# A change to a kernel

A Trainium2 kernel in Tile. Each change is traced through the code before it is run; then its result is given, and at the end why.

## The inputs

From the reference program:

~~~python
D_MODEL = 1024
BATCH = 1
SEQ = 2048
DEPTH = 1
DEC_BATCH = 1
DEC_SEQ = 64
PAST_LEN = 1024
CHUNK = 64
D_POOL = D_MODEL // 2
N_POOL_GROUPS = 4
POOL_GROUP = D_POOL // N_POOL_GROUPS
POOL_WINDOWS = (2, 4, 8, 16)
POOL_BUF = max(POOL_WINDOWS) - 1
D_LSTM = D_MODEL - D_POOL
N_HEADS = 4
HEAD_DIM = D_LSTM // N_HEADS
D_MIX = D_POOL + D_LSTM
D_IN = D_POOL + 4 * D_LSTM + 2 * N_HEADS
D_FF = 2816
CONV_W = 3
CONV_BUF = CONV_W - 1
EPS = 1e-6
kernel_name = 'hymba_pool_mlstm_convffn_stream'
_drawn_inputs = setup_inputs
def setup_inputs(seed: int = 0) -> dict:
    key = jax.random.key(seed)
    ks = jax.random.split(key, 32)
    f32 = jnp.float32
    nrm = lambda k, s, sc: jax.random.normal(k, s, f32) * sc
    b_i = nrm(ks[0], (DEPTH, N_HEADS), 0.1)
    b_f = jnp.linspace(3.0, 6.0, N_HEADS, dtype=f32)[None, :] + nrm(ks[1], (DEPTH, N_HEADS), 0.1)
    return {
        'x_prompt': nrm(ks[2], (BATCH, SEQ, D_MODEL), 1.0),
        'x_sample': nrm(ks[3], (DEC_BATCH, DEC_SEQ, D_MODEL), 1.0),
        'state_pool': nrm(ks[4], (DEPTH, DEC_BATCH, POOL_BUF, D_POOL), 1.0),
        'state_mlstm_C': nrm(ks[5], (DEPTH, DEC_BATCH, N_HEADS, HEAD_DIM, HEAD_DIM), 0.1),
        'state_mlstm_n': nrm(ks[6], (DEPTH, DEC_BATCH, N_HEADS, HEAD_DIM), 0.1),
        'state_mlstm_m': jax.random.uniform(ks[7], (DEPTH, DEC_BATCH, N_HEADS), f32, 0.0, 1.0),
        'state_conv': nrm(ks[8], (DEPTH, DEC_BATCH, CONV_BUF, 2 * D_FF), 1.0),
        'c_prompt': nrm(ks[9], (BATCH, D_MODEL), 1.0),
        'c_sample': nrm(ks[10], (DEC_BATCH, D_MODEL), 1.0),
        'w_ada': nrm(ks[11], (DEPTH, D_MODEL, 6 * D_MODEL), 0.5 * D_MODEL ** -0.5),
        'b_ada': nrm(ks[12], (DEPTH, 6 * D_MODEL), 0.01),
        'g_norm1': 1.0 + nrm(ks[13], (DEPTH, D_MODEL), 0.05),
        'w_in': nrm(ks[14], (DEPTH, D_MODEL, D_IN), D_MODEL ** -0.5),
        'b_gate': jnp.concatenate([b_i, b_f], -1),
        'w_pool': nrm(ks[15], (DEPTH, N_POOL_GROUPS, POOL_GROUP, POOL_GROUP), POOL_GROUP ** -0.5),
        's_pool': 1.0 + nrm(ks[16], (DEPTH, D_POOL), 0.05),
        'g_head': 1.0 + nrm(ks[17], (DEPTH, D_LSTM), 0.05),
        'w_out': nrm(ks[18], (DEPTH, D_MIX, D_MODEL), D_MIX ** -0.5),
        'g_norm2': 1.0 + nrm(ks[19], (DEPTH, D_MODEL), 0.05),
        'w_up': nrm(ks[20], (DEPTH, D_MODEL, 2 * D_FF), D_MODEL ** -0.5),
        'w_conv': nrm(ks[21], (DEPTH, CONV_W, 2 * D_FF), CONV_W ** -0.5),
        'b_conv': nrm(ks[22], (DEPTH, 2 * D_FF), 0.01),
        'w_down': nrm(ks[23], (DEPTH, D_FF, D_MODEL), D_FF ** -0.5),
        'g_final': 1.0 + nrm(ks[24], (D_MODEL,), 0.05),
    }
def setup_inputs(seed=0):
    import zlib
    import numpy as np
    out = dict(_drawn_inputs(seed))
    spreads = {}
    factors = {'state_pool': 3.271,
     'state_mlstm_m': 7.52,
     's_pool': 5.561,
     'g_head': 8.0,
     'b_conv': 34.177,
     'state_conv': 4.354}
    for name, (base, spread) in spreads.items():
        noise = np.random.default_rng([zlib.crc32(name.encode()), seed]).standard_normal(out[name].shape)
        drawn = base * np.exp(spread * noise) if base else spread * noise
        out[name] = __import__('jax').numpy.asarray(drawn.astype(out[name].dtype))
    for name, factor in factors.items():
        out[name] = (out[name] * factor).astype(out[name].dtype)
    return out
~~~

## The kernel

This version passes the check below. Parts that the changes do not touch are left out, as marked.

~~~python
from contextlib import ExitStack
import numpy as np
import concourse.bass as bass
import concourse.tile as tile
from concourse import mybir
from concourse._compat import with_exitstack
F32 = mybir.dt.float32
F32R = mybir.dt.float32r
AF = mybir.ActivationFunctionType
ALU = mybir.AluOpType
PSUM = bass.MemoryType.PSUM
DRAM = bass.MemoryType.DRAM
# ... lines 13 to 50 left out
def tile_layer(ctx: ExitStack, tc: tile.TileContext, xT, vecs, cst, rst, w_mod, w_ada, c_rows, w_qkou, w_v, w_pool,
# ... lines 52 to 54 left out
    cp = ctx.enter_context(tc.tile_pool(name="cp", bufs=1))
    wp = ctx.enter_context(tc.tile_pool(name="wp", bufs=WB))
    large, small, third = [ctx.enter_context(tc.tile_pool(name=nm, bufs=b, space=PSUM))
# ... lines 58 to 63 left out
    dr = ctx.enter_context(tc.tile_pool(name="dr", bufs=1, space=DRAM))
# ... lines 65 to 68 left out
    rctx, actx = ExitStack(), ExitStack()
    fctx = ctx.enter_context(ExitStack())
    sp = rctx.enter_context(tc.tile_pool(name="sp", bufs=5, side="right"))
    gap = rctx.enter_context(tc.tile_pool(name="gap", bufs=1, side="right"))
    gap = gap.tile([P, 56], F32, tag="gap", name="gap")
    mx = rctx.enter_context(tc.tile_pool(name="mx", bufs=KD, side="right"))
    hp = actx.enter_context(tc.tile_pool(name="hp", bufs=KD))
    sm = actx.enter_context(tc.tile_pool(name="sm", bufs=2))
# ... lines 77 to 99 left out
    live = [0]
# ... lines 101 to 103 left out
    x0, c0 = [[t[:, i * GT:(i + 1) * GT] for t in [big(mx.tile([P, 2, TMAX], F32R, tag="mx", name=f"mx{k}"))
                                                  for k in range(4)] for i in range(2)] for _ in range(2)]
# ... lines 106 to 130 left out
        return wp.tile([P, WN], F32, tag="raw", name="raw", bufs=RB)
# ... lines 132 to 182 left out
    for g in range(NG):
# ... lines 184 to 188 left out
        o.segs = [(0, GT, 0)] + ([(GT, TMAX, 1)] if o.last else [])
# ... lines 190 to 192 left out
        for bi, (lo, hi) in enumerate(o.blks):
            for (a, b, s) in o.segs:
# ... lines 195 to 249 left out
        held = None
# ... lines 251 to 287 left out
        u.at = pos[0]
# ... lines 289 to 368 left out
            if at == 4 and not quiet and not spare:
                tick(3)
            if spare and at in (1, 3, 4, 6):
                tick(1)
        for i in (1, 3):
            tick(i)
        for gen in list(bg[2]):
            if next(gen, 0) == 0:
                bg[2].remove(gen)
    def hl_tile(k):
        return hp.tile([P, 2, TMAX], F32R, tag="hl", name=f"hl{k}")
    def mx_tile(k):
        return mx.tile([P, 2, TMAX], F32R, tag="mx", name=f"mx{k}")
    def split(dst, src, w):
        act.activation(dst[:, 0, :w], src, AF.Copy)
        dve.tensor_tensor(out=dst[:, 1, :w], in0=src, in1=dst[:, 0, :w].bitcast(F32), op=ALU.subtract)
    def sq_acc(ssum, src, T, first):
        if first:
            act.activation(ssum[:, :T], src, AF.Square)
        else:
            s = scr()
            act.activation(s[:, :T], src, AF.Square)
            dve.tensor_tensor(out=ssum[:, :T], in0=ssum[:, :T], in1=s[:, :T], op=ALU.add)
    def ssum_tile():
        return sp.tile([P, TMAX], F32, tag="ssum", name="ssum", bufs=1)
    def rstd_cols(sums, o, out):
        ps = m2_ps()
        for ti, (lo, n, s) in enumerate(o.chunks):
            for i, t in enumerate(sums):
                pe.matmul(ps[:n, ti:ti + 1], t[:, lo:lo + n], ones[:, 0:1], start=(i == 0), stop=(i == len(sums) - 1))
        for (a, b, n, s) in o.tsegs:
            dve.tensor_scalar(out=out[:n, a:b], in0=ps[:n, a:b], scalar1=1.0 / D, scalar2=EPS,
                              op0=ALU.mult, op1=ALU.add)
            pool.tensor_tensor(out=out[:n, a:b], in0=out[:n, a:b], in1=half[:n, :b - a], op=ALU.pow)
    def rstd_rows(ssum, o, out, done):
        pt, R = m2_ps(), scr()
        for ti, (lo, n, s) in enumerate(o.chunks):
            c, d = ti % 4 * 32, ti // 4 * P
            pe.matmul(pt[c:c + 32, d:d + n], ones[:, 0:32], ssum[:, lo:lo + n], start=True, stop=True)
        dve.tensor_copy(R[:, :P], pt[:, :P])
        if o.last:
            dve.tensor_copy(R[:32, P:P + TS], pt[:32, P:P + TS])
        yield
        pt = m2_ps()
        pe.transpose(pt[:, :P], R[:, :P], ident)
        if o.last:
            pe.transpose(pt[:TS, P:P + 32], R[:32, P:P + TS], ident[:32, :32])
        pv = pt.rearrange("p (c t) -> p c t", t=32)
        for (a, b, n, s) in o.tsegs:
            dve.tensor_scalar(out=out[:n, a:b], in0=pv[:n, a:b, 0], scalar1=1.0 / D, scalar2=EPS,
                              op0=ALU.mult, op1=ALU.add)
            pool.tensor_tensor(out=out[:n, a:b], in0=out[:n, a:b], in1=half[:n, :b - a], op=ALU.pow)
        done.append(1)
    def bcast(rs, o, box):
        rb = sp.tile([P, TMAX], F32, tag="rb", name="rb", bufs=1)
        dg = scr()
        dh = sp.tile([P, TMAX], F32R, tag="scr", name="dh")
        dl = sp.tile([P, TMAX], F32R, tag="scr", name="dl")
        for (a, b, n, s) in o.tsegs:
            lo = a * P
            w = (b - a) * n
            v = dg[:n, lo:lo + w].rearrange("p (t c) -> p t c", c=n)
            dve.tensor_tensor(out=v, in0=ident[:n, :n].unsqueeze(1).broadcast_to([n, b - a, n]),
                              in1=rs[:n, a:b].unsqueeze(2).broadcast_to([n, b - a, n]), op=ALU.mult)
            act.activation(dh[:n, lo:lo + w], dg[:n, lo:lo + w], AF.Copy)
            dve.tensor_tensor(out=dl[:n, lo:lo + w], in0=dg[:n, lo:lo + w], in1=dh[:n, lo:lo + w].bitcast(F32),
                              op=ALU.subtract)
        yield
        yield
        for (a, b, n, s) in o.tsegs:
            lo = a * P
            w = (b - a) * n
            ps = m2_ps()
            pe.matmul(ps[:, :w], ones_r[:n, :], dh[:n, lo:lo + w], start=True, stop=False)
            pe.matmul(ps[:, :w], ones_r[:n, :], dl[:n, lo:lo + w], start=False, stop=True)
            act.activation(rb[:, lo:lo + w], ps[:, :w], AF.Copy)
        box.append(rb)
        yield
    def modulate(dst, x, k, rb, G, sh, o):
        t = scr()
# ... lines 449 to 454 stand in the diff
    x2d = dr.tile([KD, P, NTOK], F32, tag="x2d", name="x2d")
    h2d = dr.tile([KD, P, FT], F32, tag="h2d", name="h2d")
    Bd = dr.tile([len(BN), 4, P, 2, FH], F32, tag="Bd", name="Bd")
    RS2 = cp.tile([P, NCH], F32, tag="RS2", name="RS2")
    pool.memset(RS2, 0.0)
    RF = cp.tile([P, 6], F32, tag="RF", name="RF")
    pool.memset(RF, 0.0)
    def load_x(k, o):
        x = scr()
        nc.sync.dma_start(out=x[:, :o.T], in_=xT[k, :, o.t0:o.t0 + o.T])
        return x
    def norm_apply(o, box, h):
        xs = [big(hl_tile(k)) for k in range(KD)]
        for k, x in enumerate(xs):
            nc.sync.dma_start(out=x[:, :o.T], in_=xT[k, :, o.t0:o.t0 + o.T])
        yield
        for k, x in enumerate(xs):
            d = hl_tile(k)
            modulate(d, x, k, box[0], G1, sh1, o)
            h.append(d)
            if k != 3:
                yield
    def stat2(o, ssum):
        out = RS2[:, 4 * o.g:4 * o.g + len(o.chunks)]
        for _ in range(12):
            yield
        rstd_cols([ssum], o, out)
        yield
    def outproj(o, mix, between):
        order = [4, 5, 6, 7, 3, 2, 1, 0]
        ssum = None if o.last else ssum_tile()
        now = Urgent(nc.vector)
        nx = [load_x(n, o) for n in (0, 1)]
        for rows in [(0, 1)] + [(n,) for n in range(2, KD)]:
            xs = nx
            Ws = [Row() for _ in rows]
            pss = [[mm_ps() for _ in o.blks] for _ in rows]
            if len(rows) == 1:
                gemm(pss[0], Ws[0], mix, o, order=order, ups=(4,))
            else:
                for W, ps in zip(Ws, pss):
                    gemm(ps, W, mix, o, ks=order[:6], order=order)
                quiet.clear()
                for W, ps in zip(Ws, pss):
                    gemm(ps, W, mix, o, ks=order[6:], order=order, late=1)
            nx = [load_x(rows[-1] + 1, o)] if rows[-1] + 1 < KD else []
            for n, x, ps in zip(rows, xs, pss):
                for (bi, pa, pb, a, b, s) in o.pieces:
                    now.scalar_tensor_tensor(out=x[:, a:b], in0=ps[bi][:, pa:pb], scalar=gt1(n, s), in1=x[:, a:b],
                                             op0=ALU.mult, op1=ALU.add)
                nc.sync.dma_start(out=x2d[n, :, o.t0:o.t0 + o.T], in_=x[:, :o.T])
            if rows[0] == 0:
                between()
                if o.last:
                    ssum = fscr("ssum")
            for n, x in zip(rows, xs):
                sq_acc(ssum, x[:, :o.T], o.T, n == 0)
        if o.last:
            bg[0].append(stat2(o, ssum))
        else:
            side.append(rstd_rows(ssum, o, RS2[:, 4 * o.g:4 * o.g + len(o.chunks)], []))
    fgroups = []
    for g in range(NFG):
        o = Grp()
        o.g, o.t0, o.T = g, g * FT, FT
        o.last = g == NFG - 1
        o.segs = [(0, TP - o.t0, 0), (TP - o.t0, FT, 1)] if o.last else [(0, FT, 0)]
        o.pieces = [(i, max(a, i * FH) - i * FH, min(b, i * FH + FH) - i * FH, max(a, i * FH), min(b, i * FH + FH), s)
                    for i in range(2) for (a, b, s) in o.segs if max(a, i * FH) < min(b, i * FH + FH)]
        fgroups.append(o)
    B = []
    def fscr(dt=F32):
        if dt in ("rb", "ssum"):
            return spare[0].tile([P, FT], F32, tag=dt, name=dt)
        return spare[0].tile([P, FT], dt, tag="fscr", name="fscr", bufs=4)
    spare = []
    class Sums:
        def __init__(self):
            self.tiles = {}
        def make(self, nm, j):
# ... lines 535 to 619 left out
        after = dict(B11=[(b11, b12, b11)], B22=[(b12, b22, b12), (b22, b22, b11)], T1=[(b21, b21, b22)])
# ... lines 621 to 670 left out
    if True:
        a1 = actx.enter_context(tc.tile_pool(name="a1", bufs=1))
        a2 = actx.enter_context(tc.tile_pool(name="a2", bufs=2))
# ... lines 674 to 903 left out
        ET = mybir.EngineType
# ... lines 905 to 964 left out
        def gate_rows(o, gt, cols):
# ... lines 966 to 997 left out
            for (a, b, s) in o.segs:
# ... lines 999 to 1066 left out
        def lstm(o, hd, qko, va, cols, mix):
# ... lines 1068 to 1071 left out
            at = a2.tile([P, TMAX], F32, tag="at", name="at")
# ... lines 1073 to 1145 left out
            sf = sm.tile([P, 5], F32, tag="sf", name="sf")
            for (a, b, n, s) in o.tsegs:
                den = nd[:n, a:b, 128]
                dve.tensor_tensor(out=sf[:n, a:b], in0=den, in1=den, op=ALU.mult)
                dve.tensor_tensor(out=sf[:n, a:b], in0=sf[:n, a:b], in1=CL[:n, a:b, 2, hd], op=ALU.max)
                dve.scalar_tensor_tensor(out=sf[:n, a:b], in0=sf[:n, a:b], scalar=EPS, in1=sq[:n, a:b],
                                         op0=ALU.mult, op1=ALU.add)
                pool.tensor_tensor(out=sf[:n, a:b], in0=sf[:n, a:b], in1=half[:n, :b - a], op=ALU.pow)
                hs = nd[:n, a:b, 0:128]
                dve.tensor_tensor(out=hs, in0=hs, in1=sf[:n, a:b].unsqueeze(2).broadcast_to([n, b - a, P]),
                                  op=ALU.mult)
            def end():
                hp = scr()
                for (a, b, n, s) in o.tsegs:
                    lo, w = a * P, (b - a) * n
                    ph = m2_ps() if o.last else mm_ps()
                    for ti in range(a, b):
                        c0 = (ti - a) * n
                        pe.transpose(ph[:, c0:c0 + n], nd[:n, ti, 0:128], ident[:n, :n])
                    act.activation(hp[:, lo:lo + w], ph[:, :w], AF.Copy, scale=GH[:, hd:hd + 1])
                dve.scalar_tensor_tensor(out=hp[:, :T], in0=th[:, :T], scalar=1.0, in1=hp[:, :T],
                                         op0=ALU.add, op1=ALU.mult)
                split(mix, hp[:, :T], T)
            if hd < NH - 1:
                ends.append(end)
            else:
                for _ in range(5 - len(o.segs)):
                    yield
                end()
            yield
        def poolmix(o, gi, ps, mix):
            act, dve = Urgent(nc.scalar), Urgent(nc.vector)
            w = 2 << gi
            u = a1.tile([P, UE], F32, tag="u", name="u")
            s1 = a1.tile([P, UE], F32, tag="s1", name="s1")
            s2 = a1.tile([P, UE], F32, tag="s2", name="s2")
            E = UE if o.last else 16 + GT
            pool.tensor_copy(u[:, 0:16], UH[:, 0, gi, :])
            uo = (16, GT + 32)
            for (bi, pa, pb, a, b, s) in o.pieces:
                d0 = uo[s] + a - (GT if s else 0)
                act.activation(u[:, d0:d0 + b - a], ps[bi][:, pa:pb], AF.Copy)
            if o.last:
                pool.tensor_copy(u[:, 16 + GT:32 + GT], UH[:, 1, gi, :])
                pool.tensor_copy(PO[:, 0, gi, :], u[:, GT + 1:GT + 16])
                pool.tensor_copy(PO[:, 1, gi, :], u[:, UE - 15:UE])
            else:
                pool.tensor_copy(UH[:, 0, gi, :], u[:, GT:GT + 16])
            cur, sh, st = u, 1, 1
            bufs = [s1, s2]
            for i in range(gi + 1):
                nx = bufs[i % 2]
                dve.tensor_tensor(out=nx[:, st:E], in0=cur[:, st:E], in1=cur[:, st - sh:E - sh], op=ALU.add)
                cur = nx
                sh *= 2
                st += sh
            yield
            df = scr()
            for (a, b, s) in o.segs:
                d0 = uo[s]
                n = b - a
                if o.g == 0:
                    dve.tensor_tensor(out=df[:, 0:16], in0=cur[:, 16:32],
                                      in1=C[:, C_CNT + 16 * gi:C_CNT + 16 * gi + 16], op=ALU.mult)
                    dve.tensor_tensor(out=df[:, 0:16], in0=df[:, 0:16], in1=u[:, 16:32], op=ALU.subtract)
                    a, d0, n = 16, 32, n - 16
                dve.scalar_tensor_tensor(out=df[:, a:b], in0=cur[:, d0:d0 + n], scalar=1.0 / w, in1=u[:, d0:d0 + n],
                                         op0=ALU.mult, op1=ALU.subtract)
            split(mix, df[:, :o.T], o.T)
            yield
        def nothing():
            pass
        def leave():
            drain(1, 2, 3, 4)
            nc.sync.dma_start(out=o_pool, in_=PO)
            nc.sync.dma_start(out=o_C[:, 0], in_=SP[0])
            nc.sync.dma_start(out=o_C[:, 1], in_=SN)
            nc.sync.dma_start(out=o_m[0], in_=M[:, GT:GT + 1])
            nc.sync.dma_start(out=o_m[1], in_=M[:, TMAX + 1:TMAX + 2])
            actx.close()
# ... lines 1226 to 1231 stand in the diff
                bg[4].append(weight_sums())
            if o.g > 0:
                bg[3].append(ada(2 + o.g))
            if o.g == 0:
                with tc.manual_schedule(engines={ET.PE, ET.Activation, ET.DVE, ET.Pool}):
                    ps_v = first()
                    dve.tensor_copy(M[:, GT + 1:GT + 2], RV[:, 2:3])
                    dve.tensor_scalar(out=GH, in0=V[:, V_GH:V_GH + NH], scalar1=0.5, scalar2=None, op0=ALU.mult)
# ... lines 1240 to 1245 stand in the diff
            if o.g == 0:
                t = scr()
                nc.sync.dma_start(out=t[:P, :NH], in_=cst[:P, NCST + 512:NCST + 512 + NH])
                dve.tensor_copy(E_r, t[:P, :NH])
            if o.g == 0:
                bg[3].append(ada(2, quarter))
            if o.last:
                xs = [t[:, j * FH:(j + 1) * FH] for t in [big(mx_tile(k)) for k in range(4)] for j in range(3)]
            elif o.g:
                xs = rows_of(groups[o.g + 1])
            mix = [None] * NH + [mx_tile(NH + hd) for hd in range(NH)]
            box, hn = [], []
            q1 = None
            for hd in range(NH):
                qko = proj_qko(o, h, q1)
                q1 = proj_q(o, h) if o.g == 0 and hd == 0 else None
                if o.g == 0 and hd == 0:
                    xs = rows_of(groups[1])
                    t = scr()
                    tc.keep_in_program_order(nc.sync.dma_start(out=t[:, :512], in_=w_pool.rearrange("p g c -> p (g c)")))
                    for gi in range(4):
                        act.activation(WPT[:, gi * P:(gi + 1) * P], t[:, gi * P:(gi + 1) * P], AF.Copy,
                                       scale=V[:, V_SP + gi:V_SP + gi + 1])
                    side.append(fold())
                if o.g == 1 and hd == 0:
                    nc.sync.dma_start(out=SS, in_=st_C)
                    nc.sync.dma_start(out=UH[:, 1], in_=st_pool)
                if hd == 0:
                    drain(0)
                bg[0].append(lstm(o, hd, qko, va, cols, mix[4 + hd]))
                if hd == 0:
                    if o.last:
                        bg[1].append(norm_h(fgroups[0], xs, lambda dt: sp.tile([P, TMAX], dt, tag="scr", name="scr")))
                    else:
                        bg[1].append(norm1(groups[o.g + 1], xs, box))
            drain(3)
            while side:
                extra()
            quiet.append(1)
            mix[:NH] = [mx_tile(gi) for gi in range(NH)]
            for gi in U_ORDER:
                ps = proj(o, h)
                pg = poolmix(o, gi, ps, mix[gi])
                next(pg)
                bg[2].append(pg)
            drain(1)
            if o.last:
                outproj(o, mix, leave)
            else:
                bg[1].append(norm_apply(groups[o.g + 1], box, hn))
# ... lines 1296 to 1301 stand in the diff
    turn.update(mm=[third] * 2 + [large] * 4, m2=[small] * 2)
    PT = TP - fgroups[-1].t0
    EX = 2 + PT + 2 + TS
    UC = f1.tile([P, 2 * NF, 2], F32, tag="UC", name="UC")
    pool.memset(UC, 0.0)
    OC = f2.tile([P, 2, 2 * NF, 2], F32, tag="OC", name="OC")
    ahead[:] = [7, 4, WB, 1]
    live[0] = sum(u.w is not None for u in pend)
    todo = []
    def do(n=1):
        for _ in range(n):
            if todo:
                todo.pop(0)()
    def both_of(a, b):
        return lambda: (a(), b())
    def ext_tile(o, f, tag):
        ext = f1.tile([P, EX], F32, tag="e" + tag, name="e" + tag, bufs=EB)
        pool.tensor_copy(ext[:, 0:2], UC[:, f, :])
        if o.last:
            pool.tensor_copy(ext[:, PT + 2:PT + 4], V[:, V_SC + 2 * f:V_SC + 2 * f + 2])
        return ext
    def wc(j, f):
        return V[:, V_WC + 44 * j + f:V_WC + 44 * j + f + 1]
    def conv_scale(o, f, ext, tag):
        if o.last:
            pool.tensor_copy(OC[:, 0, f, :], ext[:, PT:PT + 2])
            pool.tensor_copy(OC[:, 1, f, :], ext[:, EX - 2:EX])
        else:
            pool.tensor_copy(UC[:, f, :], ext[:, FT:FT + 2])
        E = EX - 2 if o.last else FT
        t = f1.tile([P, EX], F32, tag="t", name="t" + tag, bufs=3)
        act.activation(t[:, :E], ext[:, 2:2 + E], AF.Identity, scale=wc(2, f), bias=V[:, V_BC + f:V_BC + f + 1])
        return t
    def conv_tap(o, f, ext, t, j):
        E = EX - 2 if o.last else FT
        dve.scalar_tensor_tensor(out=t[:, :E], in0=ext[:, j:j + E], scalar=wc(j, f), in1=t[:, :E],
                                 op0=ALU.mult, op1=ALU.add)
    def spans(o, half):
        return [(pa, pb, a + 2 + 2 * s) for (i, pa, pb, a, b, s) in o.pieces if i == half]
    later = []
    def behind():
        while later:
            later.pop(0)()
    def product(bk, Bo, nm, first):
        pump()
        settle()
        U = get_unit()
        if first:
            bk.start(FH)
        for kc in range(4):
            for pi, (a, b) in enumerate(PASSES):
                pe.matmul(bk.t[:, :FH], U[:, a, kc * P:(kc + 1) * P], Bo.at(nm, kc, b),
                          start=(first and kc == 0 and pi == 0), stop=(kc == 3 and pi == 2), skip_group_check=not first)
            if kc % 2:
                tick(0)
        live[0] -= 1
        behind()
    def plus(o, half, ext, u, bk):
        for (a, b, d) in spans(o, half):
            dve.tensor_tensor(out=ext[:, d:d + b - a], in0=bk.t[:, a:b], in1=u[:, a:b], op=ALU.add)
    def copied(o, half, ext, bk):
        for (a, b, d) in spans(o, half):
            act.activation(ext[:, d:d + b - a], bk.t[:, a:b], AF.Copy)
    class Bank:
        wide = 0
        def __init__(self):
            self.t = mm_ps()
        def start(self, w):
            self.wide = w
    free = []
    def take(seeded=False):
        while len(free) + len(used) < 6:
            free.append(Bank())
        i = next((i for i, bk in enumerate(free) if bk.wide >= FH), 0) if seeded else 0
        bk = free.pop(i)
        used.append(bk)
        if seeded and bk.wide < FH:
            pe.matmul(bk.t[:, :FH], ones_r, B[-1].at("B11", 0, 0), start=True, stop=True)
            bk.start(FH)
        return bk
# ... lines 1382 to 1424 left out
    class Pair:
# ... lines 1426 to 1503 left out
        def gate(self):
# ... lines 1505 to 1508 left out
            for (a, b, s) in self.o.segs:
# ... lines 1510 to 1567 left out
        def split_hi(self):
            self.d = f2.tile([P, 2, FT], F32R, tag="av", name="av", bufs=AVB)
            for (a, b, s) in self.o.segs:
                act.activation(self.d[:, 0, a:b], self.tg[:, a + 2 * s:b + 2 * s], AF.Copy)
            self.av[self.i] = self.d
        def split_lo(self):
            for (a, b, s) in self.o.segs:
# ... lines 1575 to 1599 left out
        tiles = [(t, min(P, FT - t)) for t in range(0, FT, P)]
# ... lines 1601 to 1620 left out
        tiles = [(t, min(P, hi - t)) for t in range(lo, hi, P)]
# ... lines 1622 to 1692 left out
    ET = mybir.EngineType
    fctx.enter_context(tc.manual_schedule(engines={ET.PE, ET.Activation, ET.DVE, ET.Pool}))
    def rows_add(o, n, lo, hi, bk):
        for (a, b, s) in o.segs:
# ... lines 1697 to 1790 left out
    for o in fgroups:
        Bo = B[o.g]
        held = None
        for pi, part in enumerate(PARTS[o.g]):
# ... lines 1795 to 1849 left out
            def down_end(n, bks, secs):
# ... lines 1851 to 1856 left out
                if ends and n == KD - 1:
                    sq7 = fscr()
                    for (a, b, s) in o.segs:
# ... lines 1860 to 1979 left out
~~~

## The check

Each version is built for the chip and then run in the instruction-level simulator with its race detector on. The run must end, and the outputs must be finite and agree with the reference within bounds. A version can fail by a data race, a semaphore race, a deadlock, NaN or inf, wrong values, a read of memory that it has not written, or a refusal by the build. The simulator fills memory that was never written with NaN and refuses most reads of bytes that still belong to an earlier tile. Tile gives a tile its slot at its first write; tiles of one tag take their slots in the order in which the code first writes them, while other ready work may be reordered; a deadlock over slots is found when the kernel is built. The race detector takes semaphore waits and drains, with what follows from them, as order. Queue order serves between TensorE's matmuls and transposes, except in the row-tile case below; on another engine it does not order a compute instruction's write after an earlier compute instruction's read, whatever the distance. It also counts as data races, when nothing orders them, two engines on one PSUM bank and 32-partition quadrant, reads included; two matmuls from different row tiles of one tiling mode into one bank and quadrant; and two Pool instructions in which different Q7 cores both read or both write the same 16 partitions, the cores being counted from each operand's start partition. A wait on an engine's compute instruction covers its earlier compute instructions. Most reads of SBUF or PSUM bytes last written under another tensor's name are refused, padding included.

## Change 1, to the kernel above

~~~diff
--- before.py
+++ after.py
@@ -449,6 +449,7 @@
         for (a, b, s) in o.segs:
             dve.scalar_tensor_tensor(out=t[:, a:b], in0=x[:, a:b], scalar=G[:, k, s:s + 1], in1=rb[:, a:b],
                                      op0=ALU.mult, op1=ALU.mult)
+        for (a, b, s) in o.segs:
             act.activation(dst[:, 0, a:b], t[:, a:b], AF.Identity, bias=sh(k, s))
             dve.scalar_tensor_tensor(out=dst[:, 1, a:b], in0=t[:, a:b], scalar=sh(k, s),
                                      in1=dst[:, 0, a:b].bitcast(F32), op0=ALU.add, op1=ALU.subtract)
@@ -1226,6 +1227,7 @@
             spare.append(fctx.enter_context(tc.tile_pool(name="f1", bufs=1)))
             B.append(Sums())
             bg[1].append(norm_sums(fgroups[0], B[0], fscr))
+        ctl = ExitStack()
         for o in groups:
             drain(1)
             if o.g == 1:
@@ -1240,6 +1242,7 @@
                     small_inputs()
                     cols = []
                     va = proj_v(o, h, cols)
+                ctl.enter_context(tc.manual_schedule(engines={ET.PE, ET.Activation, ET.DVE, ET.Pool}))
             else:
                 cols = []
                 va = proj_v(o, h, cols)
@@ -1296,6 +1299,7 @@
                 outproj(o, mix, nothing)
             h = hn
         drain(1, 2, 3, 4)
+        ctl.close()
         rctx.close()
     f1 = spare[0]
     f2 = fctx.enter_context(tc.tile_pool(name="f2", bufs=1, side="right"))
~~~

### Trace

1. Hunks in order.
 - `modulate`: the segment loop is cut in two. All `t[:, a:b]` products come first, then the ACT write of `dst[:, 0]` and the DVE write of `dst[:, 1]`. Touches tags "scr" and "hl", and `rb`.
 - `ctl = ExitStack()` before the group loop: no memory.
 - `ctl.enter_context(tc.manual_schedule(...))` at the end of the `o.g == 0` branch: PE, Activation, DVE and Pool follow the code's order from there.
 - `ctl.close()` after `drain(1, 2, 3, 4)`, before `rctx.close()`.

2. Data flow of the new `modulate`. For a single segment (0, GT) the three instructions keep their order. For a last group they become stt(0), stt(1), act(0), stt'(0), act(1), stt'(1). `t` is written in both ranges before it is read, and the ranges are disjoint. stt' reads `dst[:, 0, a:b]` after the ACT write of that same range. Operands, dtypes and memories are as before. Every value is identical, and Tile tracks these edges between DVE and ACT.

3. Scope of the context. `with tc.manual_schedule(...)` ends after `va = proj_v(o, h, cols)`, and the new line stands at the `with`'s indentation, so the two are successive and not nested. `ctl` is entered once, at `o.g == 0`, and closed after the loop. The later `fctx.enter_context(tc.manual_schedule(...))` comes after that close. `ET` is assigned in the same function ahead of it. No name is missing.

4. Pools inside the context. `leave` calls `actx.close()` and opens "f1" through `fctx` while `ctl` is open. `ctl` is its own stack, so neither close pops the other. The order actx, f1, ctl, rctx leaves pool nesting as it was. No tile is added, so no space changes.

5. Main question: does fixed engine order make a slot wait on an instruction behind it? Take `norm_apply`. `hp` has `bufs=KD`, that is 1024/128 = 8. `xs = [big(hl_tile(k)) ...]` fills all 8 slots, then `d = hl_tile(k)` needs a ninth, available once `xs[k]` is released by its last stt.
 - Old loop in a group with two segments, k=0: act(0) is the first write of `d` and needs the slot of `xs[0]`; stt(1) still has to read `xs[0]`. In fixed order DVE stands at stt'(0), which waits for act(0), which waits for stt(1) behind stt'(0). That is a cycle.
 - New loop: stt(0) and stt(1) finish reading `xs[0]`, the slot is free, act(0) writes `d`. The middle trip k=4 and last trip k=7 go the same way, each taking the slot of its own row.
 The split in the first hunk opens exactly this cycle.

6. Tag "scr", `bufs=5`, in `outproj`. Rows (0,1) hold two x tiles; `load_x` of row 2 makes three; `sq_acc` adds `s`, four; a `modulate` tick adds `t`, which dies inside the same step. In single-row trips x, next x, `s`, `t` make four. The `dh`, `dl` of `bcast` live over two yields, and `drain(1)` stands before `outproj`. The printed steps stay within five.

7. Tags "u", "s1", "s2" are `bufs=1`. `next(pg)` for a group writes `u`; the second half of the previous `pg`, which reads the old `u`, is run by `for gen in list(bg[2])` at the end of a tick sequence. If that sequence ends each `proj`, the read precedes the next `u` in code. The function that calls it is left out in part. The last `pg` finishes in `outproj`, whose first gemms use `order[:6]` = 4,5,6,7,3,2, leaving `mix[1]` and `mix[0]` for `late=1`.

8. Tag "mx", 8 slots. In the last group `xs` takes four and `mix[4:8]` four; `mix[0:4]` then need `xs` released. `norm_h` reads `xs` from `bg[1]` while the heads run, but its body is left out, so whether its last read precedes the first `split(mix, ...)` cannot be settled here. The PSUM slots of `mm_ps` and `m2_ps` inside `lstm` are likewise unprinted.

9. Races. The manual context fixes order; Tile's dependency waits remain for every pair of engines and for DMA. No wait is removed by a printed line. The DMAs stay on `nc.sync`, outside the named engines, so row loads can still start when slots open.

10. Weighing. Values and races are untouched. The one real risk is a build-time slot deadlock. The riskiest access is act(0)'s first write of `d`, closed by the second `for (a, b, s) in o.segs:`. Step 8 stays open without a printed fault. The forecast is a pass, with deadlock the likeliest failure.

Verdict before the run: it passes the check (chance of passing: 73 in 100).

### Result

The version passed the check.

## Why change 1 passed

A near version deadlocked:

~~~text
DeadlockException: Deadlock detected!
Tile hl0_5507 (needed by I-5510, InstActivation from kernel.py::452) is waiting for a slot of tag 'hl' of pool 'hp' (bufs=8); all of that tag's slots are held by hl0_5459, hl1_5460, hl2_5461, hl3_5462, hl4_5463, hl5_5464, hl6_5465, hl7_5466.
Tile raw_5682 (needed by I-5683, InstDMACopy from kernel.py::291) is waiting for a slot of tag 'raw' (without tag= or offset=, a tile's tag is its name) of pool 'wp' (bufs=5); all of that tag's slots are held by raw_5557, raw_5574, raw_5615, raw_5632, raw_5665.
[cut]
~~~

From that version to this one:

~~~diff
--- before.py
+++ after.py
@@ -450,4 +450,5 @@
             dve.scalar_tensor_tensor(out=t[:, a:b], in0=x[:, a:b], scalar=G[:, k, s:s + 1], in1=rb[:, a:b],
                                      op0=ALU.mult, op1=ALU.mult)
+        for (a, b, s) in o.segs:
             act.activation(dst[:, 0, a:b], t[:, a:b], AF.Identity, bias=sh(k, s))
             dve.scalar_tensor_tensor(out=dst[:, 1, a:b], in0=t[:, a:b], scalar=sh(k, s),
~~~

The fragile place is `norm_apply` under the order that `ctl.enter_context(tc.manual_schedule(...))` imposes. `xs = [big(hl_tile(k)) for k in range(KD)]` takes all eight "hl" slots, so `d = hl_tile(k)` gets a slot only when a row tile is released. That slot is claimed at the first write of `d`, the Activation instruction on `dst[:, 0, a:b]`.

In a group with two segments the uncut loop puts that write between two reads of the row. DVE's second product, which reads `x[:, a:b]` for segment 1, stands in DVE's queue behind segment 0's write of `dst[:, 1, a:b]`. That write reads `dst[:, 0, a:b]`, so it waits for Activation; Activation waits for the slot; the slot waits for DVE's second product.

The near version shows this: `hl0_5507`, needed by an `InstActivation`, waits while `hl0_5459` to `hl7_5466` hold all of 'hl' (bufs=8). It differs only by the second `for (a, b, s) in o.segs:`. With that line both products finish reading the row before Activation first writes `d`. The deciding rule, a slot given at the first write, is the check's; the message shows the wait. The cycle through DVE is read from the code. The 'raw' wait is likely a consequence of the stall.

On a chip. No chip run of this version is shown, and a pass in the simulator leaves that open.

The trace in hindsight. The forecast was right. Step 5 decided it: it found the eight slots, the two-segment cycle and the line that opens it, and the near version's message names that very tag. The pass settles the doubts left in steps 6 to 8 as far as the build and simulator go: tag "scr", the single-buffered "u", the "mx" slots and the PSUM slots did not deadlock under the fixed order. Step 7 rested partly on the left-out caller of the tick sequence, and step 8 on the left-out body of `norm_h` and the unprinted parts of `lstm`; both said so. Step 6 counted only printed holders of "scr".

To carry over. When a manual schedule fixes engine order over a helper that loops over segments, check whether the first write of a tile needing a full tag's slot, or an instruction that waits for that write, precedes in any engine's queue a later segment's read of the tile that must free it.
